# A change to a kernel

A Trainium2 kernel in raw Bass. Each change is traced through the code before it is run; then its result is given, and at the end why.

## The inputs

From the reference program:

~~~python
D_MODEL = 1024
BATCH = 1
SEQ = 256
DEPTH = 1
DEC_BATCH = 8
DEC_SEQ = 1
PAST_LEN = 1024
PAGE_SIZE = 128
CONV_WIDTH = D_MODEL // 4
CONV_K = 3
ATTN_HEAD_DIM = 64
ATTN_HEADS = (D_MODEL - CONV_WIDTH) // ATTN_HEAD_DIM
ATTN_WIDTH = ATTN_HEADS * ATTN_HEAD_DIM
D_MIX = CONV_WIDTH + ATTN_WIDTH
D_IN_PROJ = 3 * CONV_WIDTH + 3 * ATTN_WIDTH
DILATED_PATTERNS = ((128, 1), (512, 4), (2048, 16))
WINDOW_MAX = max(w for w, _ in DILATED_PATTERNS)
ATTN_SCALE = 1.0 / math.sqrt(ATTN_HEAD_DIM)
N_BUCKETS = 32
MAX_DISTANCE = WINDOW_MAX
MEM_TOKENS = 256
MEM_HEADS = 4
MEM_HEAD_DIM = D_MODEL // MEM_HEADS
MEM_WIDTH = MEM_HEADS * MEM_HEAD_DIM
MEM_SCALE = 1.0 / math.sqrt(MEM_HEAD_DIM)
N_EXPERTS = 32
TOP_K = 4
D_FF = D_MODEL
SWIGLU_LIMIT = 7.0
SWIGLU_ALPHA = 1.702
EXPERT_BLOCK = 128
LN_EPS = 1e-5
DEEPNORM_ALPHA = (2 * DEPTH) ** 0.25
DEEPNORM_BETA = (8 * DEPTH) ** -0.25
NEG_INF = -1e30
kernel_name = 'hymba_conv_dilated_attn_moe_decoder_step'
~~~

The reference program's inputs, by name, type and shape:

~~~text
x_prompt: float32 [1, 256, 1024]
x_sample: float32 [8, 1, 1024]
mem_prompt: float32 [1, 256, 1024]
cache_win_k: float32 [1, 8, 1024, 12, 64]
cache_win_v: float32 [1, 8, 1024, 12, 64]
state_conv: float32 [1, 8, 2, 256]
cache_mem_k: float32 [1, 8, 256, 4, 256]
cache_mem_v: float32 [1, 8, 256, 4, 256]
rel_bias_table: float32 [32, 12]
w_in: float32 [1, 1024, 3072]
w_conv: float32 [1, 3, 256]
w_out: float32 [1, 1024, 1024]
ln1_g: float32 [1, 1024]
ln1_b: float32 [1, 1024]
w_mem_q: float32 [1, 1024, 1024]
w_mem_k: float32 [1, 1024, 1024]
w_mem_v: float32 [1, 1024, 1024]
w_mem_o: float32 [1, 1024, 1024]
ln2_g: float32 [1, 1024]
ln2_b: float32 [1, 1024]
w_router: float32 [1, 1024, 32]
b_router: float32 [1, 32]
w_gate_up: float32 [1, 32, 1024, 2048]
b_gate_up: float32 [1, 32, 2048]
w_down: float32 [1, 32, 1024, 1024]
b_down: float32 [1, 32, 1024]
ln3_g: float32 [1, 1024]
ln3_b: float32 [1, 1024]
~~~

## The kernel

This version passes the check below. Parts that the changes do not touch are left out, as marked.

~~~python
import math
from contextlib import ExitStack
import numpy as np
import concourse.bass as bass
from concourse import mybir
F32 = mybir.dt.float32
BF16 = mybir.dt.bfloat16
F32R = mybir.dt.float32r
I32 = mybir.dt.int32
ALU = mybir.AluOpType
ACT = mybir.ActivationFunctionType
AX = mybir.AxisListType
P = 128
D = 1024
DC = D // P
NP_ = 256
NS = 8
T = NP_ + NS
TCH = [(0, P), (P, P), (2 * P, NS)]
CW = 256
H = 12
E = 64
AW = H * E
HP = H // 2
NPROJ = 3 * CW + 3 * AW
MH = 4
MT = 256
NX = 32
TOPK = 4
SLOTS = 64
# ... lines 31 to 37 left out
ROWB = (4, 0)
# ... lines 39 to 51 left out
    half = 16
# ... lines 53 to 63 left out
    parts["iota"] = np.tile(np.arange(1, SLOTS + 1), (P, 2))
    own = np.zeros((P, NS * H))
# ... lines 66 to 86 left out
    rows = lambda i: [("qb", i), ("wk", 2 * i), ("wk", 2 * i + 1)]
# ... lines 88 to 105 left out
def decoder_layer(nc, x_prompt, x_sample, mem_prompt, cache_win_k, cache_win_v, state_conv, cache_mem_k,
# ... lines 107 to 110 left out
    with ctx:
        def sem(name):
            return ctx.enter_context(nc.semaphore(name))
# ... lines 114 to 120 left out
        arena = ctx.enter_context(nc.sbuf_tensor("arena", [P, ARENA], F32))
# ... lines 122 to 125 left out
        nswi = ctx.enter_context(nc.sbuf_tensor("nswi", [1, 4], I32))
        ps = ctx.enter_context(nc.psum_tensor("ps", [P, 8, 512], F32))
        psf = ps[:, :, :].rearrange("p b n -> p (b n)")
# ... lines 129 to 137 left out
        def view(a, *dims):
            n = int(np.prod(dims))
            v = arena[:, a:a + n] if a < ARENA else late[:, a - ARENA:a - ARENA + n]
            if len(dims) == 2:
                return v.rearrange("p (a b) -> p a b", a=dims[0])
            if len(dims) == 3:
                return v.rearrange("p (a b c) -> p a b c", a=dims[0], b=dims[1])
            return v
        a_const = region(NCONST)
        cst = view(a_const, NCONST)
        def con(name):
            a, n = CONST_AT[name]
            return cst[:, a:a + n]
        ident = con("ident")
# ... lines 152 to 154 left out
        def tiny(n):
            a = cut[0]
            cut[0] += n
            assert cut[0] <= 700
            return small[:, a:a + n]
        a_xT = region(DC * T)
        xT = view(a_xT, DC, T)
        a_xh = region(3 * D)
        xh = view(a_xh, 3, D)
        a_bgu = region(2 * D)
        bgu3 = view(a_bgu, D).bitcast(BF16)
        xs3 = view(a_bgu + D, D // 2).bitcast(BF16)
# ... lines 167 to 209 left out
        gcol, bcol = ([par[:, 6 + DC * (2 * i + j):6 + DC * (2 * i + j) + DC] for i in range(2)] for j in range(2))
        par_rows = view(a_xh + D + 384, P)
        mx, nm, sm, rs = (tiny(4).rearrange("p (a b) -> p a b", a=2) for _ in range(4))
        ssm = tiny(8)
        stats = tiny(36).rearrange("p (t n) -> p t n", t=3)
        mv = tiny(6).rearrange("p (t n) -> p t n", t=3)
        rstd = tiny(6).rearrange("p (t n) -> p t n", t=3)
# ... lines 217 to 223 stand in the diff
        dself = tiny(H)
        pick_s = tiny(NS)
        mean_w = tiny(P)
        squares_s = tab8[:, 0:DC * NS].rearrange("p (c n) -> p c n", c=DC)
        sums_s = tab8[:, DC * NS:(DC + 2) * NS].rearrange("p (k n) -> p k n", k=2)
        part_s = xh[:, 2, :]
        x_s = xT[:, :, NP_:T]
        a_low = a_small + cut[0]
        tiny(P)
        beforeb, onesb = (arena[:, a_low + 64 * i:a_low + 64 * i + 64].bitcast(BF16) for i in range(2))
        one3 = tiny(NX)
        m0 = a_proj
        xTe = view(m0, DC, P)
# ... lines 237 to 240 left out
        actT = view(m0 + 3072, 4, P)
        yb = view(m0 + 3584, 2, 512)
        wr = view(m0 + 4608, DC, NX)
# ... lines 244 to 265 stand in the diff
        yo = view(a_tail, 3, D)
        landed = [sem(f"landed{s}") for s in range(RING)]
# ... lines 268 to 271 left out
        s_par = sem("s_par")
        s_late = sem("s_late")
# ... lines 274 to 276 left out
        s_kvst = sem("s_kvst")
# ... lines 278 to 294 left out
        s_bt = sem("s_bt")
        s_bt_out = sem("s_bt_out")
# ... lines 297 to 313 left out
        s_xs = sem("s_xs")
# ... lines 315 to 320 left out
        s_first = sem("s_first")
        s_yz = sem("s_yz")
# ... lines 323 to 325 left out
        s_sc = sem("s_sc")
# ... lines 327 to 352 left out
        s_sq = sem("s_sq")
        s_xh = sem("s_xh")
# ... lines 355 to 368 stand in the diff
        s_yo = sem("s_yo")
        s_g3d = sem("s_g3d")
        dve_own = sem("dve_own")
        e_sel = sem("e_sel")
        e_selg = sem("e_selg")
# ... lines 374 to 379 stand in the diff
        e_u2 = sem("e_u2")
        e_sig = sem("e_sig")
# ... lines 382 to 386 left out
        e_dn = sem("e_dn")
# ... lines 388 to 394 left out
        e_pos = sem("e_pos")
# ... lines 396 to 468 left out
        def by_unit(v):
            return v.rearrange("p (u s q) -> p u s q", u=DC // 2, s=2)
        def every_second(v):
            return v.rearrange("p (u q s) -> p u s q", u=DC // 2, s=2)
# ... lines 473 to 583 left out
        def _(pool):
# ... lines 585 to 589 left out
            nc.gpsimd.tensor_copy(tab8[0:NX + 1, :].rearrange("p (b h) -> p b h", b=NS),
                                  tab[0:NX + 1, :].unsqueeze(1).broadcast_to((NX + 1, NS, H))).then_inc(s_zero, 1)
            pool.dma_start(par_rows[0:6, :], w_conv[0].rearrange("k (c p) -> (k c) p", p=P)).then_inc(s_par, 16)
# ... lines 593 to 600 stand in the diff
            pool.wait_ge(s_bt_out, 1)
            pool.dma_start(scratch_bias, b_row[0:H, :].unsqueeze(1).broadcast_to((H, SHIFTS, 384))).then_inc(
# ... lines 603 to 644 left out
            pool.wait_ge(s_qscr, 32)
            for i in MEM_PAIRS:
# ... lines 647 to 660 stand in the diff
            nc.gpsimd.tensor_tensor(y1, y1, g3[:, 0, :], ALU.mult).then_inc(s_y1, 1)
            pool.wait_ge(s_y1, 1)
            nc.gpsimd.tensor_tensor(y1, y1, g3[:, 1, :], ALU.add).then_inc(s_y1, 1)
        @block.scalar
        def _(act):
# ... lines 666 to 732 left out
            def sample_exp(k, n, own_score):
# ... lines 734 to 736 left out
                if own_score:
                    nc.scalar.activation(es[0:n, 256:257], ssm[0:n, 0:1], ACT.Exp,
                                         bias=ssm[0:n, 2:3]).then_inc(s_sex, 1)
            def sample_av_out(k, width):
                for g in range(2):
                    act.wait_ge(s_sav, 2 * k + g + 1)
                    nc.scalar.copy(avs[:, g, 0:width], psf[:, 2048 + 1024 * g:2048 + 1024 * g + width]).then_inc(
                        s_sav_out, 1)
            def layer_norm(k):
# ... lines 746 to 756 stand in the diff
                    nc.scalar.activation(xT[:, c, 0:NP_], ps[:, 2 + c % 4, 0:NP_], ACT.Identity,
                                         bias=bcol[k][:, c:c + 1], scale=gcol[k][:, c:c + 1]).then_inc(s_lt_out, 1)
            def last_layer_norm():
                for i, t in enumerate(LORDER):
# ... lines 761 to 763 left out
                    if i == 0:
                        act.wait_ge(s_mr, 4 + 1)
                        nc.scalar.activation(yo[0:n, t, :], psf[0:n, 512 * LASTB[t]:512 * LASTB[t] + D],
                                             ACT.Identity, bias=mv[0:n, t, 1:2], scale=rstd[0:n, t, 1:2]).then_inc(
# ... lines 768 to 774 stand in the diff
                dense_out(n, mqT[:, n - 40, 0:NP_], NP_, 1.0 / 16)
            for h in range(H, H + MH + 2):
                if h < H + MH:
# ... lines 778 to 782 left out
                if h >= H + 2:
                    act.wait_ge(s_av, h - 1)
                    j = h - 2 - H
                    nc.scalar.copy(mixT[:, 2 * j:2 * j + 2, 0:NP_],
# ... lines 787 to 811 stand in the diff
                    nc.scalar.activation(sg_, g2, ACT.Sigmoid, scale=1.702).then_inc(e_sig, 1)
# ... lines 813 to 820 stand in the diff
                else:
                    nc.scalar.copy(yb, ps[:, 4:6, :]).then_inc(e_yb, 1)
            with act.Fori(0, pairs_but_one) as it:
# ... lines 824 to 827 left out
        def _(dve):
            own = [0]
            def link(ins):
                own[0] += 1
                ins.then_inc(dve_own, 1)
                dve.wait_ge(dve_own, own[0])
# ... lines 834 to 857 left out
            dve.wait_ge(s_bt, 1)
            nc.vector.tensor_copy(b_row[0:H, :], ps[0:H, 4, 0:384]).then_inc(s_bt_out, 1)
            nc.vector.tensor_copy(bsm, ps[:, 5, 0:2 * H].rearrange("p (c h) -> p c h", c=2)).then_inc(s_bt_out, 1)
# ... lines 861 to 866 stand in the diff
                nc.vector.tensor_copy(dst, psf[0:n, 512 * b:512 * b + width]).then_inc(s_nat_out, 1)
            def bias_rest(n, half, i):
# ... lines 869 to 891 left out
            link(nc.vector.tensor_tensor(pick_s, ident[:, 24:32], ident[:, 56:64], ALU.add))
            link(nc.vector.tensor_tensor(pick_s, pick_s, ident[:, 88:96], ALU.add))
# ... lines 894 to 900 stand in the diff
            nc.vector.tensor_copy(ur[:, :, 0:NS], u[:, :, NP_:T]).then_inc(s_conv, 1)
# ... lines 902 to 935 left out
            nc.vector.tensor_copy(beforeb, con("before")).then_inc(s_low, 1)
# ... lines 937 to 1008 left out
                    nc.vector.tensor_tensor(selfw[0:NS, 0:n], ps[0:NS, 6, 0:n], con("own")[0:NS, :],
                                            ALU.mult).then_inc(s_spT_out, 1)
# ... lines 1011 to 1046 left out
            def scale_of(k, i, t, shift):
# ... lines 1048 to 1050 left out
                if shift:
                    nc.vector.scalar_tensor_tensor(mv[0:n, t, 1:2], mv[0:n, t, 0:1], -1.0, rstd[0:n, t, 1:2],
                                                   ALU.mult, ALU.mult).then_inc(s_mr, 1)
            def layer_norm(k):
# ... lines 1055 to 1060 stand in the diff
                        nc.vector.tensor_copy(part_s[:, 512 * half:512 * half + 512], ps[:, 6 + half, :]).then_inc(
                            s_mqs_out, 1)
                for c in range(1, DC, 2):
                    dve.wait_ge(s_lt, DC * k + c + 1)
                    nc.vector.tensor_scalar(xT[:, c, 0:NP_], ps[:, 2 + c % 4, 0:NP_], gcol[k][:, c:c + 1],
                                            bcol[k][:, c:c + 1], ALU.mult, ALU.add).then_inc(s_lt_odd, 1)
            tokens = lambda v: v.unsqueeze(1).broadcast_to((P, DC, NS))
            channels = lambda v: v.unsqueeze(2).broadcast_to((P, DC, NS))
# ... lines 1069 to 1082 left out
            def sample_centred(k):
# ... lines 1084 to 1086 left out
                nc.vector.tensor_reduce(sums_s[:, 1, :], squares_s.rearrange("p c n -> p n c"), AX.X,
                                        ALU.add).then_inc(s_sx2, 1)
            def sample_variance(k):
                dve.wait_ge(s_sv, k + 1)
                nc.vector.tensor_scalar(sums_s[:, 0, :], ps[:, 6, 72:72 + NS], EPS, None, ALU.add).then_inc(s_sve, 1)
# ... lines 1092 to 1099 stand in the diff
                for i, t in enumerate(LORDER):
                    n = TCH[t][1]
# ... lines 1102 to 1136 left out
            residual(32, 7, 8)
            layer_norm(0)
# ... lines 1139 to 1144 stand in the diff
                b = h % 2
                dve.wait_ge(s_sc, h + 1)
                link(nc.vector.tensor_reduce(mx[:, b, :], ps[:, 4 + b, :].rearrange("p (c m) -> p c m", c=2), AX.X,
# ... lines 1148 to 1166 left out
            residual(48, 5, 7)
            sample_variance(1)
# ... lines 1169 to 1192 stand in the diff
            wide = lambda v: v.broadcast_to((P, 3, NX))
            own[0] += 2
            nc.vector.tensor_tensor(gtm, lgt, wide(top8[:, :, 3:4]), ALU.is_gt).then_inc(dve_own, 1)
# ... lines 1196 to 1198 left out
            for t in range(3):
                own[0] += 1
                nc.vector.tensor_tensor_scan(cum[:, t, :], con("ones")[:, 0:NX], eqm[:, t, :], left[:, t:t + 1],
# ... lines 1202 to 1270 stand in the diff
                dve.wait_ge(e_act, k + 1)
# ... lines 1272 to 1279 left out
            def add_scattered(n):
                dve.wait_ge(e_y_out, DC * n + 1)
                for c in range(DC):
                    dve.wait_ge(e_y, DC * n + (c + 1))
                    nc.vector.tensor_tensor(xT[:, c, :], xT[:, c, :], ps[:, 2 + c % 2, 0:T], ALU.add).then_inc(
                        e_y_out, 1)
# ... lines 1286 to 1293 stand in the diff
                nc.vector.tensor_copy(SelT[0:64, 1, :], ps[64:P, 3, 0:T]).then_inc(e_st_out, 1)
                nc.vector.tensor_copy(SelT[64:P, 1, :], ps[0:64, 3, 0:T]).then_inc(e_st_out, 1)
# ... lines 1296 to 1309 stand in the diff
        def _(pe):
            mm = nc.tensor.matmul
            tp = nc.tensor.transpose
# ... lines 1313 to 1319 left out
            for c in range(DC):
# ... lines 1321 to 1324 left out
                tp(ps[:, b, 0:P], x2[:, 0, cols], ident)
                tp(ps[:, b, P:2 * P], x2[:, 1, cols], ident)
# ... lines 1327 to 1333 stand in the diff
                        pe.wait_ge(s_mT_out, c - 3)
                    tp(ps[:, 4 + c % 4, 0:P], m2_[:, 0, P * c:P * c + P], ident)
                    tp(ps[:, 4 + c % 4, P:2 * P], m2_[:, 1, P * c:P * c + P], ident).then_inc(s_mT, 1)
            def small_turns():
# ... lines 1338 to 1343 left out
                for c in range(2):
                    mm(ps[:, 5, c * H:(c + 1) * H], oh[:, 384 + c * P:384 + (c + 1) * P], tb, start=True, stop=True)
                mm(ps[0:NS * H, 5, 32:33], tab8[0:NX + 1, :], oh[:, 640:641], start=True, stop=True)
                for c in range(2):
# ... lines 1348 to 1354 stand in the diff
            def dense_half(what, i, tiles, behind=None):
                arrived(pe, (what, i))
                w = quarters((what, i))
                count = len(tiles)
                n0 = TILE0[what] + count * (i // 2)
                for j in range(count):
                    n = n0 + j
                    if i % 2 == 0 and n >= 4:
                        pe.wait_ge(s_dn_out, n - 3)
                    out, lhs, rhs = tiles[j]
                    for k in range(4):
                        kk = 4 * (i % 2) + k
                        ins = mm(out(n), lhs(w, k, kk), rhs(w, k, kk), start=(kk == 0), stop=(kk == 7))
                    if i % 2:
                        ins.then_inc(s_dn, 1)
                    if i % 2 == 0 and j == count - 1:
                        ins.then_inc(s_half, 1)
                    if behind and j in behind:
                        behind[j]()
# ... lines 1374 to 1535 left out
            def sample_means(k):
                pe.wait_ge(s_mw, 1)
                pe.wait_ge(s_sx, k + 1)
                mm(ps[:, 6, 64:64 + NS], mean_w, sums_s[:, 0, :], start=True, stop=True).then_inc(s_sm, 1)
# ... lines 1540 to 1567 stand in the diff
                for i in range(4):
                    arrived(pe, ("wmq", i))
# ... lines 1570 to 1638 left out
                    ins.then_inc(s_av, 1)
            pe.wait_ge(s_av_out, H + MH)
# ... lines 1641 to 1677 stand in the diff
                    for t in range(2):
# ... lines 1679 to 1701 stand in the diff
                        w, x = bgu3[0:3 * NX, :], selE[0:3 * NX, a, :]
                    for gu in range(2):
                        for j in range(2):
                            ins = mm(ps[64 * j:64 * j + 64, 6 * a + gu, :], x,
                                     w[:, D * gu + 512 * j:D * gu + 512 * j + 512], start=(c < 0), stop=(c == 7),
                                     skip_group_check=True)
# ... lines 1708 to 1732 left out
            def down(r, k, behind=None):
                for i in range(4):
                    item_arrived(pe, r, ITEM_AT[k, 8 + i])
                    w = expert_slot(ITEM_AT[k, 8 + i]).rearrange("p (k n) -> p k n", k=2)
                    for kk in range(2):
                        m = 2 * i + kk
                        x = actT[:, m % 4, 64 * (m // 4):64 * (m // 4) + 64]
                        for j in range(2):
                            half = j if k % 2 == 0 else 1 - j
# ... lines 1742 to 1745 left out
                        behind()
            def scatter(it, c):
# ... lines 1748 to 1754 stand in the diff
                    pe.wait_ge(e_at_out, 2 * it + 1)
# ... lines 1756 to 1775 left out
            def pair(r, j, last=False):
                it = 2 * r + j
                pe.wait_ge(e_gx_out, it + 1)
                pe.wait_ge(e_sb, it + 1)
                pe.wait_ge(e_u2, 2 * it + 1)
                def sum_first():
                    pe.wait_ge(e_u2, 2 * it + 3)
                    for half in range(2):
                        sum_turned(0, half)
                gate_up(r, 2 * j, it)
                gate_up(r, 2 * j + 1, it, last)
                pe.wait_ge(e_at_out, 2 * it + 2)
                down(r, 2 * j, sum_first if last else None)
                pe.wait_ge(e_act, 2 * it + 3)
                turn_act()
                if not last:
                    pe.wait_ge(e_u2, 2 * it + 3)
                    pe.wait_ge(e_sel, it + 2)
                    gather()
                pe.wait_ge(e_at_out, 2 * it + 3)
                if last:
                    sum_turned(1, 0)
                down(r, 2 * j + 1)
# ... lines 1799 to 1834 left out
~~~

## The check

Each version is built for the chip and then run in the instruction-level simulator with its race detector on. The run must end, and the outputs must be finite and agree with the reference within bounds. A version can fail by a data race, a semaphore race, a deadlock, NaN or inf, wrong values, a read of memory that it has not written, or a refusal by the build. The simulator fills memory that was never written with NaN and refuses most reads of bytes that still belong to an earlier tile. The race detector takes semaphore waits and drains, with what follows from them, as order. Queue order serves between TensorE's matmuls and transposes, except in the row-tile case below; on another engine it does not order a compute instruction's write after an earlier compute instruction's read, whatever the distance. It also counts as data races, when nothing orders them, two engines on one PSUM bank and 32-partition quadrant, reads included; two matmuls from different row tiles of one tiling mode into one bank and quadrant; and two Pool instructions in which different Q7 cores both read or both write the same 16 partitions, the cores being counted from each operand's start partition. A wait on an engine's compute instruction covers its earlier compute instructions. Most reads of SBUF or PSUM bytes last written under another tensor's name are refused, padding included.

## Change 1, to the kernel above

~~~diff
--- before.py
+++ after.py
@@ -217,7 +217,8 @@
         tab = tiny(H)
         tab8 = tiny(NS * H)
         bsm = tiny(2 * H).rearrange("p (c h) -> p c h", c=2)
-        brc = tiny(1)
+        brow = tiny(NX)
+        gather_gb = tiny(2 * DC).rearrange("p (i c) -> p i c", i=2)
         bself = tiny(1)
         warm = tiny(2)
         sself = tiny(1)
@@ -244,22 +245,23 @@
         g3 = view(m0 + 4864, 2, D)
         m1 = m0 + 4864 + 2 * D
         assert m1 + 768 + 2 * T + 2 * SLOTS <= a_mix + DC * T
-        Sel = view(m1, 3 * SLOTS).bitcast(BF16).rearrange("p (t a s) -> p t a s", t=3, a=2)
+        Sel = view(m1, 2 * SLOTS).bitcast(BF16).rearrange("p (t a s) -> p t a s", t=2, a=2)
+        SelS = view(m1 + 192, 2, SLOTS)
         SelG = view(m1 + 384, 3, 2, SLOTS)
         SelT = view(m1 + 768, 2, T)
         selE = view(m1 + 768 + 2 * T, SLOTS).bitcast(BF16).rearrange("p (a s) -> p a s", a=2)
         x3 = view(a_xh, 3 * D).bitcast(BF16).rearrange("p (t k n) -> p t k n", t=2, k=3)
-        rest = view(m0 + 1024, 2, D)
-        rest_s = view(m0, D)
-        mid_s = view(a_bgu + D + D // 2, D // 2).bitcast(BF16)
+        xh2 = view(m0 + 1024, 2, D)
+        rest = view(m0, D)
+        xs_rows = view(a_bgu + D, D)
         m2 = a_vnat
         lgt, gtm, eqm, cum, posm, gat, rex = (view(m2 + 96 * i, 3, NX) for i in (0, 1, 2, 3, 5, 6, 7))
         msk = view(m2 + 384, 48).bitcast(BF16).rearrange("p (t e) -> p t e", t=3)
-        lgTs = view(m2 + 768, T)
+        minus = view(m2 + 1072, P // 2).bitcast(BF16)
         top8 = view(m2 + 768 + T, 3, 8)
         left, rsum = (view(m2 + 792 + T + 3 * i, 3) for i in range(2))
         cmax, over, lim4 = view(m2 + 798 + T, 1), view(m2 + 799 + T, 1), view(m2 + 800 + T, 4)
-        assert 804 + T <= 2 * AW
+        assert 804 + T <= 1072 and 1072 + P // 2 <= 2 * AW
         assert a_lg == a_memv + 2048
         extra = [view(a, 2048) for a in (a_memv, a_lg, a_memT, a_tail + D)]
         extra_whole = view(a_memv, 4096)
@@ -355,14 +357,18 @@
         s_lt = sem("s_lt")
         s_lt_out = sem("s_lt_out")
         s_lt_odd = sem("s_lt_odd")
-        s_x2 = sem("s_x2")
-        s_x1 = sem("s_x1")
-        s_xr = sem("s_xr")
-        s_x2b = sem("s_x2b")
-        s_x3 = sem("s_x3")
         s_xz = sem("s_xz")
+        s_xhs = sem("s_xhs")
+        s_srow = sem("s_srow")
+        s_srow_out = sem("s_srow_out")
+        s_rts = sem("s_rts")
         s_rt = sem("s_rt")
-        s_rt_out = sem("s_rt_out")
+        s_cnt = sem("s_cnt")
+        s_route = sem("s_route")
+        s_three = sem("s_three")
+        s_less = sem("s_less")
+        s_gatT_out = sem("s_gatT_out")
+        s_split = sem("s_split")
         s_gex = sem("s_gex")
         s_low = sem("s_low")
         s_nsw = sem("s_nsw")
@@ -374,6 +380,7 @@
         e_sb = sem("e_sb")
         e_gx = sem("e_gx")
         e_gx_out = sem("e_gx_out")
+        e_gx_odd = sem("e_gx_odd")
         e_wu = sem("e_wu")
         e_gu = sem("e_gu")
         e_g2 = sem("e_g2")
@@ -593,8 +600,7 @@
             for i, v in enumerate((ln1_g, ln1_b, ln2_g, ln2_b)):
                 pool.dma_start(par_rows[6 + DC * i:6 + DC * i + DC, :], v[0].rearrange("(c p) -> c p", p=P)).then_inc(
                     s_par, 16)
-            with nc.allow_non_contiguous_dma(reason="one router bias per row"):
-                pool.dma_start(brc[0:NX, :], b_router[0].rearrange("(e a) -> e a", a=1)).then_inc(s_par, 16)
+            pool.dma_start(brow, b_router.broadcast_to((P, NX))).then_inc(s_par, 16)
             for i in range(3):
                 pool.dma_start(bgu_f[NX * i:NX * i + NX, :], b_gate_up[0]).then_inc(s_bgu, 16)
             pool.dma_start(o_sconv[0, :, 0, :], state_conv[0, :, 1, :]).then_inc(s_stored, 16)
@@ -647,14 +653,25 @@
                 spread("mqb", scratch_mq, D, i, s_mq[i])
             pool.wait_ge(s_kvst, 96)
             pool.dma_start(wr, w_router[0].rearrange("(c p) e -> p c e", p=P)).then_inc(s_late, 16)
+            for tl in (lgt, posm):
+                nc.gpsimd.memset(tl, 0.0).then_inc(s_low, 1)
+            pool.wait_ge(s_sc, H + MH)
+            nc.gpsimd.memset(yb, 0.0).then_inc(s_yz, 1)
+            pool.wait_ge(s_yz, 1)
+            pool.dma_start(yb[0:NX], b_down[0].rearrange("e (h n) -> e h n", h=2)).then_inc(s_first, 16)
             pool.wait_ge(s_dn, 56)
             pool.dma_start(g3[:, 0, :], ln3_g.broadcast_to((P, D))).then_inc(s_g3, 16)
             pool.dma_start(g3[:, 1, :], ln3_b.broadcast_to((P, D))).then_inc(s_g3, 16)
-            pool.wait_ge(s_yz, 1)
-            pool.dma_start(yb[0:NX], b_down[0].rearrange("e (h n) -> e h n", h=2)).then_inc(s_first, 16)
-            for t in range(2):
-                pool.wait_ge(s_x2b, t + 1)
-                nc.gpsimd.tensor_tensor(x3[:, t, 2, :], rest[:, t, :], x3[:, t, 1, :], ALU.subtract).then_inc(s_x3, 1)
+            nc.gpsimd.memset(SelT, 0.0).then_inc(s_yz, 1)
+            hi0 = by_unit(x3[:, 0, 0, :])
+            pool.wait_ge(s_xh, 3)
+            nc.gpsimd.tensor_copy(hi0, every_second(xh2[:, 0, :])).then_inc(s_split, 1)
+            pool.wait_ge(s_split, 1)
+            nc.gpsimd.tensor_tensor(by_unit(rest), every_second(xh2[:, 0, :]), hi0, ALU.subtract).then_inc(s_split, 1)
+            pool.wait_ge(s_split, 2)
+            nc.gpsimd.tensor_copy(x3[:, 0, 1, :], rest).then_inc(s_split, 1)
+            pool.wait_ge(s_split, 3)
+            nc.gpsimd.tensor_tensor(x3[:, 0, 2, :], rest, x3[:, 0, 1, :], ALU.subtract).then_inc(s_split, 1)
             y1 = yo[:, LORDER[0], :]
             pool.wait_ge(s_g3, 32)
             pool.wait_ge(s_xh, 5)
@@ -746,11 +763,17 @@
                 nc.scalar.activation(warm[:, k:k + 1], con("ones")[:, 0:1], ACT.Sqrt)
                 act.wait_ge(s_sve, k + 1)
                 nc.scalar.activation(sums_s[:, 0, :], sums_s[:, 0, :], ACT.Sqrt).then_inc(s_svq, 1)
+                if k == 1:
+                    act.wait_ge(s_srow, 1)
+                    act.wait_ge(s_xz, 1)
+                    nc.scalar.copy(by_unit(xs_rows[0:NS, :]), every_second(psf[0:NS, 3072:3072 + D])).then_inc(
+                        s_srow_out, 1)
+                rows_of = (xh, xh2)[k]
                 for t in range(2):
                     act.wait_ge(s_var, 2 * k + t + 1)
                     nc.scalar.activation(rstd[:, t, 0:1], rstd[:, t, 0:1], ACT.Sqrt).then_inc(s_sq, 1)
                     act.wait_ge(s_mr, 2 * k + t + 1)
-                    nc.scalar.activation(xh[:, t, :], psf[:, 512 * ROWB[t]:512 * ROWB[t] + D], ACT.Identity,
+                    nc.scalar.activation(rows_of[:, t, :], psf[:, 512 * ROWB[t]:512 * ROWB[t] + D], ACT.Identity,
                                          bias=mv[:, t, 1:2], scale=rstd[:, t, 1:2]).then_inc(s_xh, 1)
                 for c in range(0, DC, 2):
                     act.wait_ge(s_lt, DC * k + c + 1)
@@ -768,7 +791,7 @@
                                                  s_xh, 1)
             sample_exp(0, NS * H, True)
             sample_av_out(0, AW)
-            act.wait_ge(s_bt_out, 5)
+            act.wait_ge(s_bt_out, 6)
             act.wait_ge(s_mst, 32)
             layer_norm(0)
             for n in range(40, 48):
@@ -787,25 +810,25 @@
                                    ps[:, 7, :].rearrange("p (c n) -> p c n", c=2)).then_inc(s_av_out, 1)
             sample_av_out(1, D)
             layer_norm(1)
-            for t, (_, n) in enumerate(TCH):
-                act.wait_ge(s_x2, t + 1)
-                b = (4, 6, 2)[t]
-                if t == 0:
-                    act.wait_ge(s_xz, 1)
-                nc.scalar.copy(by_unit(x3[:, t, 0, :] if t < 2 else xs3[0:n, :]),
-                               every_second(psf[0:n, 512 * b:512 * b + D])).then_inc(s_x1, 1)
-            for t, (_, n) in enumerate(TCH):
-                act.wait_ge(s_xr, t + 1)
-                nc.scalar.copy(x3[:, t, 1, :] if t < 2 else mid_s[0:n, :],
-                               rest[:, t, :] if t < 2 else rest_s[0:n, :]).then_inc(s_x2b, 1)
-            act.wait_ge(s_rt_out, 3)
+            rest1 = psf[:, 512 * ROWB[1]:512 * ROWB[1] + D]
+            nc.scalar.copy(by_unit(x3[:, 1, 0, :]), every_second(xh2[:, 1, :])).then_inc(s_three, 1)
+            act.wait_ge(s_less, 1)
+            nc.scalar.copy(x3[:, 1, 1, :], rest1).then_inc(s_three, 1)
+            act.wait_ge(s_less, 2)
+            nc.scalar.copy(x3[:, 1, 2, :], rest1).then_inc(s_three, 1)
+            act.wait_ge(s_route, 2)
             nc.scalar.activation(rex, rex, ACT.Exp).then_inc(s_gex, 1)
+            def x_scaled(n):
+                act.wait_ge(e_gx, n)
+                for c in range(4):
+                    ins = nc.scalar.activation(xTe[:, c, :], ps[:, 6, P * c:P * c + P], ACT.Identity,
+                                               bias=gather_gb[:, 1, c:c + 1], scale=gather_gb[:, 0, c:c + 1])
+                ins.then_inc(e_gx_out, 1)
             act.wait_ge(s_nsw, 4)
             act.sem_inc(e_yb, 1)
             act.sem_inc(e_at_out, 1)
             pairs_but_one = act.value_load(nswi[0:1, 3:4], min_val=15, max_val=79)
-            act.wait_ge(e_gx, 1)
-            nc.scalar.copy(xTe, ps[:, 6:8, :].rearrange("p b (c n) -> p (b c) n", n=P)).then_inc(e_gx_out, 1)
+            x_scaled(1)
             def pair(it, last=False):
                 for a in range(2):
                     act.wait_ge(e_g2, 2 * it + (a + 1))
@@ -813,8 +836,7 @@
                     act.wait_ge(e_at, 2 * it + (a + 2))
                     nc.scalar.copy(actT, ps[:, 2, :].rearrange("p (q n) -> p q n", q=4)).then_inc(e_at_out, 1)
                 if not last:
-                    act.wait_ge(e_gx, it + 2)
-                    nc.scalar.copy(xTe, ps[:, 6:8, :].rearrange("p b (c n) -> p (b c) n", n=P)).then_inc(e_gx_out, 1)
+                    x_scaled(2 * it + 3)
                 act.wait_ge(e_dn, 2 * it + 2)
                 if last:
                     nc.scalar.copy(yb[:, 0, :], ps[:, 4, :]).then_inc(e_yb, 1)
@@ -861,6 +883,8 @@
             nc.vector.tensor_copy(bself[0:NS * H, :], ps[0:NS * H, 5, 32:33]).then_inc(s_bt_out, 1)
             nc.vector.tensor_copy(stT, ps[:, 6, 0:32].rearrange("p (c n) -> p c n", c=2)).then_inc(s_bt_out, 1)
             nc.vector.tensor_copy(par, ps[:, 6, 32:32 + 6 + 4 * DC]).then_inc(s_bt_out, 1)
+            nc.vector.tensor_copy(gather_gb, ps[:, 6, 96:96 + 2 * DC].rearrange("p (i c) -> p i c", i=2)).then_inc(
+                s_bt_out, 1)
             def rows_out(k, dst, n, width):
                 b = NATB[k]
                 dve.wait_ge(s_nat, k + 1)
@@ -894,7 +918,7 @@
             nc.vector.tensor_tensor(pick_s, pick_s, ident[:, 120:128], ALU.add).then_inc(s_pick, 1)
             dve.wait_ge(s_dn_out, 6)
             dve.wait_ge(s_par, 16 * 6)
-            dve.wait_ge(s_bt_out, 5)
+            dve.wait_ge(s_bt_out, 6)
             u = proj[:, GC0:GC0 + 2, :]
             link(nc.vector.tensor_tensor(u, u, proj[:, HH0:HH0 + 2, :], ALU.mult))
             low_parts(12, 13)
@@ -1055,6 +1079,11 @@
                 stats_of(k, 0, 0, ROWB[0])
                 stats_of(k, 1, 1, ROWB[1], lambda: scale_of(k, 0, 0, True))
                 scale_of(k, 1, 1, True)
+                if k == 1:
+                    dve.wait_ge(s_low, 5)
+                    dve.wait_ge(s_rts, 1)
+                    link(nc.vector.tensor_tensor(lgt[0:NS, 2, :], ps[0:NS, 6, 2 * NX:3 * NX], brow[0:NS, :], ALU.add))
+                    link(nc.vector.max(top8[:, 2, :], lgt[:, 2, :]))
                 if k == 0:
                     dve.wait_ge(s_mqs, 1)
                     for half in range(2):
@@ -1092,8 +1121,9 @@
             def sample_scaled(k):
                 dve.wait_ge(s_svq, k + 1)
                 link(nc.vector.reciprocal(sums_s[:, 0, :], sums_s[:, 0, :]))
-                link(nc.vector.tensor_tensor(x_s, x_s, tokens(sums_s[:, 0, :]), ALU.mult))
-                link(nc.vector.tensor_tensor(x_s, x_s, channels(gcol[k]), ALU.mult))
+                nc.vector.tensor_tensor(squares_s, x_s, tokens(sums_s[:, 0, :]), ALU.mult).then_inc(s_xhs, 1)
+                dve.wait_ge(s_xhs, k + 1)
+                link(nc.vector.tensor_tensor(x_s, squares_s, channels(gcol[k]), ALU.mult))
                 nc.vector.tensor_tensor(x_s, x_s, channels(bcol[k]), ALU.add).then_inc(s_xs, 1)
             def last_layer_norm():
                 dve.wait_ge(s_g3, 32)
@@ -1139,6 +1169,8 @@
             dve.wait_ge(s_nat, 8)
             nc.vector.tensor_scalar(qs_nat[0:NS, :], psf[0:NS, 3072:3072 + D], 1.0 / 16, None, ALU.mult).then_inc(
                 s_nat_out, 1)
+            dve.wait_ge(s_kvst, 96)
+            nc.vector.tensor_scalar(minus, ident, -1.0, None, ALU.mult).then_inc(s_low, 1)
             for b in KEYS_IN_TURN[:KEYS_FIRST]:
                 key_scores(b)
             def mem_head_max(h):
@@ -1169,24 +1201,10 @@
             sample_scaled(1)
             residual(48, 7, 8)
             layer_norm(1)
-            dve.wait_ge(s_kvst, 96)
-            for tl in (lgt, posm, gat, SelT, yb):
-                ins = nc.vector.memset(tl, 0.0)
-                if tl is not yb:
-                    own[0] += 1
-                    ins.then_inc(dve_own, 1)
-            ins.then_inc(s_yz, 1)
-            dve.wait_ge(dve_own, own[0])
             dve.wait_ge(s_rt, 1)
-            nc.vector.tensor_scalar(lgTs[0:NX, :], ps[0:NX, 0, 0:T], brc[0:NX, :], None, ALU.add).then_inc(
-                s_rt_out, 1)
-            dve.wait_ge(s_rt, 2)
-            own[0] += 2
-            nc.vector.tensor_copy(lgt[:, 0:2, :], ps[:, 1, 0:2 * NX].rearrange("p (t e) -> p t e", t=2)).then_inc(
-                dve_own, 1)
-            nc.vector.tensor_copy(lgt[0:NS, 2, :], ps[0:NS, 1, 2 * NX:3 * NX]).then_inc(dve_own, 1)
-            dve.wait_ge(dve_own, own[0])
-            for t in range(3):
+            link(nc.vector.tensor_tensor(lgt[:, 0:2, :], ps[:, 6, 0:2 * NX].rearrange("p (t e) -> p t e", t=2),
+                                         brow.unsqueeze(1).broadcast_to((P, 2, NX)), ALU.add))
+            for t in range(2):
                 own[0] += 1
                 nc.vector.max(top8[:, t, :], lgt[:, t, :]).then_inc(dve_own, 1)
             dve.wait_ge(dve_own, own[0])
@@ -1202,69 +1220,64 @@
                                              ALU.mult, ALU.add).then_inc(dve_own, 1)
             dve.wait_ge(dve_own, own[0])
             link(nc.vector.scalar_tensor_tensor(cum, cum, float(TOPK), eqm, ALU.is_le, ALU.mult))
-            nc.vector.tensor_tensor(msk, cum, gtm, ALU.add).then_inc(s_rt_out, 1)
-            nc.vector.tensor_tensor(rex, lgt, wide(top8[:, :, 0:1]), ALU.subtract).then_inc(s_rt_out, 1)
-            def rest_of(t):
-                n = TCH[t][1]
-                b = (4, 6, 2)[t]
-                dve.wait_ge(s_x1, t + 1)
-                nc.vector.tensor_tensor(by_unit(rest[:, t, :] if t < 2 else rest_s[0:n, :]),
-                                        every_second(psf[0:n, 512 * b:512 * b + D]),
-                                        by_unit(x3[:, t, 0, :] if t < 2 else xs3[0:n, :]),
-                                        ALU.subtract).then_inc(s_xr, 1)
-            rest_of(0)
-            dve.wait_ge(s_rt_out, 2)
-            dve.wait_ge(s_rt, 3)
+            nc.vector.tensor_tensor(msk, cum, gtm, ALU.add).then_inc(s_route, 1)
+            nc.vector.tensor_tensor(rex, lgt, wide(top8[:, :, 0:1]), ALU.subtract).then_inc(s_route, 1)
+            dve.wait_ge(s_route, 1)
+            dve.wait_ge(s_cnt, 1)
             own[0] += 2
-            nc.vector.scalar_tensor_tensor(posm[:, 0:2, :], ps[:, 1, 128:192].rearrange("p (t e) -> p t e", t=2),
+            nc.vector.scalar_tensor_tensor(posm[:, 0:2, :], ps[:, 4, 0:2 * NX].rearrange("p (t e) -> p t e", t=2),
                                            1.0, msk[:, 0:2, :], ALU.add, ALU.mult).then_inc(dve_own, 1)
-            nc.vector.scalar_tensor_tensor(posm[0:NS, 2:3, :], ps[0:NS, 1, 192:224].unsqueeze(1), 1.0,
+            nc.vector.scalar_tensor_tensor(posm[0:NS, 2:3, :], ps[0:NS, 4, 2 * NX:3 * NX].unsqueeze(1), 1.0,
                                            msk[0:NS, 2:3, :], ALU.add, ALU.mult).then_inc(dve_own, 1)
             dve.wait_ge(dve_own, own[0])
-            for k in (1, 2):
-                own[0] += 1
-                nc.vector.tensor_copy(posm[32 * k:32 * k + NS, 2, :], posm[0:NS, 2, :]).then_inc(dve_own, 1)
-            dve.wait_ge(dve_own, own[0])
-            four = (P, 3, 2, SLOTS)
-            iota4 = con("iota").rearrange("p (a s) -> p a s", a=2).unsqueeze(1).broadcast_to(four)
+            four = (P, 2, 2, SLOTS)
+            iota = con("iota").rearrange("p (a s) -> p a s", a=2)
+            iota4 = iota.unsqueeze(1).broadcast_to(four)
+            few = (NS, 2, SLOTS)
             def select(q):
-                nc.vector.tensor_tensor(Sel, iota4, posm[:, :, bass.ds(q, 2)].unsqueeze(3).broadcast_to(four),
+                nc.vector.tensor_tensor(SelS[0:NS], iota[0:NS], posm[0:NS, 2, bass.ds(q, 2)].unsqueeze(2).broadcast_to(
+                    few), ALU.is_equal)
+                nc.vector.tensor_tensor(Sel, iota4, posm[:, 0:2, bass.ds(q, 2)].unsqueeze(3).broadcast_to(four),
                                         ALU.is_equal).then_inc(e_sel, 1)
             def pick_biases(q):
                 nc.vector.tensor_copy(selE[0:3 * NX], one3[0:3 * NX, bass.ds(q, 2)].unsqueeze(2).broadcast_to(
                     (3 * NX, 2, SLOTS))).then_inc(e_sb, 1)
             def advance(q, n):
                 dve.wait_ge(e_sel, n)
-                nc.vector.tensor_tensor(SelG, Sel, gat[:, :, bass.ds(q, 2)].unsqueeze(3).broadcast_to(four),
+                nc.vector.tensor_tensor(SelG[0:NS, 2], SelS[0:NS], gat[0:NS, 2, bass.ds(q, 2)].unsqueeze(
+                    2).broadcast_to(few), ALU.mult)
+                nc.vector.tensor_tensor(SelG[:, 0:2], Sel, gat[:, 0:2, bass.ds(q, 2)].unsqueeze(3).broadcast_to(four),
                                         ALU.mult).then_inc(e_selg, 1)
                 nc.vector.tensor_scalar(posm[:, :, bass.ds(q, 2)], posm[:, :, bass.ds(q, 2)], -float(SLOTS), None,
                                         ALU.add).then_inc(e_pos, 1)
+            def x_scaled(n):
+                dve.wait_ge(e_gx, n)
+                for c in range(4, DC):
+                    ins = nc.vector.tensor_scalar(xTe[:, c, :], ps[:, 7, P * (c - 4):P * (c - 4) + P],
+                                                  gather_gb[:, 0, c:c + 1], gather_gb[:, 1, c:c + 1], ALU.mult,
+                                                  ALU.add)
+                ins.then_inc(e_gx_odd, 1)
             select(0)
-            rest_of(1)
-            rest_of(2)
-            link(nc.vector.tensor_reduce(cmax[0:1, :], ps[0:1, 1, 224:256], AX.X, ALU.max))
+            pick_biases(0)
+            link(nc.vector.tensor_reduce(cmax[0:1, :], ps[0:1, 4, 96:96 + NX], AX.X, ALU.max))
             link(nc.vector.tensor_scalar(lim4[0:1, :], con("limit")[0:1, :], cmax[0:1, :], None, ALU.is_lt))
             link(nc.vector.tensor_reduce(over[0:1, :], lim4[0:1, :], AX.X, ALU.add))
             for i, (per, at0) in enumerate(((16.0, 16.0), (8.0, 8.0), (8.0, 7.0), (16.0, 15.0))):
                 nc.vector.tensor_scalar(nswi[0:1, i:i + 1], over[0:1, :], per, at0, ALU.mult, ALU.add).then_inc(
                     s_nsw, 1)
-            pick_biases(0)
-            dve.wait_ge(s_x2b, 3)
-            nc.vector.tensor_copy(xs3[32:32 + NS, :], mid_s[0:NS, :]).then_inc(s_x3, 1)
-            nc.vector.tensor_tensor(xs3[64:64 + NS, :], rest_s[0:NS, :], mid_s[0:NS, :], ALU.subtract).then_inc(
-                s_x3, 1)
+            x_scaled(2)
             dve.wait_ge(s_gex, 1)
             link(nc.vector.tensor_tensor(rex, rex, msk, ALU.mult))
             link(nc.vector.tensor_reduce(rsum, rex, AX.X, ALU.add))
             link(nc.vector.reciprocal(rsum, rsum))
-            nc.vector.tensor_tensor(gat, rex, wide(rsum.unsqueeze(2)), ALU.mult).then_inc(s_rt_out, 1)
-            dve.wait_ge(s_rt_out, 4)
+            nc.vector.tensor_tensor(gat, rex, wide(rsum.unsqueeze(2)), ALU.mult).then_inc(s_route, 1)
+            dve.wait_ge(s_route, 3)
             advance(0, 1)
-            dve.wait_ge(s_x2, 3)
             nc.vector.tensor_scalar(xT, xT, ALPHA, None, ALU.mult).then_inc(s_alpha, 1)
-            dve.wait_ge(s_rt, 4)
+            dve.wait_ge(s_cnt, 2)
+            dve.wait_ge(s_yz, 2)
             for half in range(2):
-                nc.vector.tensor_copy(SelT[0:NX, half, :], ps[0:NX, 3, 0:T]).then_inc(s_rt_out, 1)
+                nc.vector.tensor_copy(SelT[0:NX, half, :], ps[0:NX, 3, 0:T]).then_inc(s_gatT_out, 1)
             def clamp(k, b):
                 dve.wait_ge(e_gu, k + 1)
                 nc.vector.tensor_scalar(g2, ps[:, b, :], 7.0, None, ALU.min).then_inc(e_g2, 1)
@@ -1286,8 +1299,8 @@
             dve.wait_ge(s_alpha, 1)
             for first in (e_u2, e_st_out, e_act, e_y_out):
                 dve.sem_inc(first, 1)
-            pairs = dve.value_load(nswi[0:1, 0:1], min_val=16, max_val=80)
-            with dve.Fori(0, pairs) as it:
+            pairs_but_one = dve.value_load(nswi[0:1, 3:4], min_val=15, max_val=79)
+            def pair(it, last=False):
                 add_scattered(it)
                 dve.wait_ge(e_st, it + 1)
                 nc.vector.tensor_copy(SelT[:, 0, :], ps[:, 3, 0:T]).then_inc(e_st_out, 1)
@@ -1296,14 +1309,21 @@
                 clamp(2 * it, 0)
                 swiglu(2 * it)
                 q = ((it + 1) % 16) * 2
-                dve.wait_ge(e_pos, it + 1)
-                dve.wait_ge(e_selg, it + 1)
-                select(q)
-                advance(q, it + 2)
+                if not last:
+                    dve.wait_ge(e_pos, it + 1)
+                    dve.wait_ge(e_selg, it + 1)
+                    select(q)
+                    advance(q, it + 2)
                 clamp(2 * it + 1, 6)
-                pick_biases(q)
+                if not last:
+                    pick_biases(q)
                 swiglu(2 * it + 1)
-            dve.wait_ge(e_dn, 2 * pairs)
+                if not last:
+                    x_scaled(2 * it + 4)
+            with dve.Fori(0, pairs_but_one) as it:
+                pair(it)
+            pair(pairs_but_one, last=True)
+            dve.wait_ge(e_dn, 2 * pairs_but_one + 2)
             nc.vector.tensor_copy(yb[:, 1, :], ps[:, 5, :]).then_inc(s_yb_last, 1)
             last_layer_norm()
         @block.tensor
@@ -1327,7 +1347,7 @@
                 tp(ps[:, b, NP_:T], xh[0:NS, 2, cols], ident[0:NS, 0:NS]).then_inc(s_xT, 1)
             def turn_memory():
                 arrived(pe, ("mp", 0))
-                pe.wait_ge(s_bt_out, 5)
+                pe.wait_ge(s_bt_out, 6)
                 m2_ = halves(("mp", 0))
                 for c in range(DC):
                     if c >= 4:
@@ -1348,7 +1368,16 @@
                     tp(ps[:, 6, 16 * c:16 * c + 16], xh[0:2 * NS, 0, P * c:P * c + P], ident[0:2 * NS, 0:2 * NS])
                 pe.wait_ge(s_par, 16 * 6)
                 n_par = 6 + 4 * DC
-                tp(ps[:, 6, 32:32 + n_par], par_rows[0:n_par, :], ident[0:n_par, 0:n_par]).then_inc(s_bt, 1)
+                tp(ps[:, 6, 32:32 + n_par], par_rows[0:n_par, :], ident[0:n_par, 0:n_par])
+                every = par_rows[0:n_par, :].rearrange("p (q s) -> p s q", s=2)
+                for i in range(2):
+                    row = 6 + DC * (2 + i)
+                    to = ps[:, 6, 96 + DC * i:96 + DC * i + DC].rearrange("p (u s) -> p s u", s=2)
+                    for j in range(2):
+                        of_row = ident[0:n_par, row:row + DC].rearrange("p (u j) -> p j u", j=2)[:, j, :]
+                        for s in range(2):
+                            ins = mm(to[64 * j:64 * j + 64, s, :], every[:, s, :], of_row, start=True, stop=True)
+                ins.then_inc(s_bt, 1)
             def stay_awake(n, out):
                 for _ in range(n):
                     mm(out, ident, ident, start=True, stop=True)
@@ -1540,28 +1569,53 @@
             def sample_squares(k):
                 pe.wait_ge(s_sx2, k + 1)
                 mm(ps[:, 6, 72:72 + NS], mean_w, sums_s[:, 1, :], start=True, stop=True).then_inc(s_sv, 1)
-            def layer_norm(k, meanwhile=None):
+            def sample_rows():
+                pe.wait_ge(s_xhs, 2)
+                for c in range(DC):
+                    ins = tp(psf[0:NS, 3072 + P * c:3072 + P * c + P], squares_s[:, c, :], ident)
+                ins.then_inc(s_srow, 1)
+            def sample_logits():
+                pe.wait_ge(s_xs, 2)
+                pe.wait_ge(s_srow_out, 1)
+                pe.wait_ge(s_late, 16)
+                for c in range(DC):
+                    ins = mm(ps[0:NS, 6, 2 * NX:3 * NX], x_s[:, c, :], wr[:, c, :], start=(c == 0), stop=(c == DC - 1),
+                             skip_group_check=True)
+                ins.then_inc(s_rts, 1)
+                stay_awake(6, ps[:, 7, 0:P])
+            def logits_of(c):
+                for t in range(2):
+                    ins = mm(ps[:, 6, NX * t:NX * t + NX], xT[:, c, P * t:P * t + P], wr[:, c, :], start=(c == 0),
+                             stop=(c == DC - 1), skip_group_check=True)
+                return ins
+            def layer_norm(k, meanwhile):
                 pe.wait_ge(s_dn_out, 40 if k == 0 else 56)
                 for t in range(2):
                     b = ROWB[t]
                     for c in range(DC):
                         ins = tp(psf[:, 512 * b + P * c:512 * b + P * c + P], xT[:, c, P * t:P * t + P], ident)
                     ins.then_inc(s_ln, 1)
-                if meanwhile:
-                    meanwhile()
+                meanwhile()
+                rows_of = (xh, xh2)[k]
                 for t in range(2):
                     pe.wait_ge(s_xh, 2 * k + t + 1)
                     for c in range(4):
-                        ins = tp(ps[:, 2 + c, P * t:P * t + P], xh[:, t, P * c:P * c + P], ident)
+                        ins = tp(ps[:, 2 + c, P * t:P * t + P], rows_of[:, t, P * c:P * c + P], ident)
                         if t == 1:
                             ins.then_inc(s_lt, 1)
                 for c in range(4, DC):
                     pe.wait_ge(s_lt_odd if c % 2 else s_lt_out, 4 * k + (c - 4) // 2 + 1)
                     for t in range(2):
-                        ins = tp(ps[:, 2 + c % 4, P * t:P * t + P], xh[:, t, P * c:P * c + P], ident)
+                        ins = tp(ps[:, 2 + c % 4, P * t:P * t + P], rows_of[:, t, P * c:P * c + P], ident)
                     ins.then_inc(s_lt, 1)
-                pe.wait_ge(s_lt_out, 4 * k + 4)
-                pe.wait_ge(s_lt_odd, 4 * k + 4)
+                    if k == 1:
+                        logits_of(c - 4)
+                for c in range(4, DC):
+                    pe.wait_ge(s_lt_odd if c % 2 else s_lt_out, 4 * k + c // 2 + 1)
+                    if k == 1:
+                        ins = logits_of(c)
+                if k == 1:
+                    ins.then_inc(s_rt, 1)
             def sample_queries():
                 pe.wait_ge(s_xs, 1)
                 pe.wait_ge(s_svq, 1)
@@ -1641,37 +1695,35 @@
             dense_half("wmo", 1, out_columns, {0: lambda: sample_values(1, MH, "mv", D),
                                                3: lambda: sample_values_turned(1, D)})
             dense_half("wmo", 2, out_columns, {1: lambda: sample_dense(1, "wmo"), 3: lambda: sample_columns(1)})
-            dense_half("wmo", 3, out_columns, {0: lambda: sample_means(1), 2: lambda: sample_squares(1)})
-            layer_norm(1)
-            pe.wait_ge(s_xs, 2)
-            pe.wait_ge(s_late, 16)
-            for c in range(DC):
-                ins = mm(ps[0:NX, 0, 0:T], wr[:, c, :], xT[:, c, :], start=(c == 0), stop=(c == 7))
-            ins.then_inc(s_rt, 1)
-            def x2_rows(t):
-                (t0, n), b = TCH[t], (4, 6, 2)[t]
-                for c in range(DC):
-                    ins = tp(psf[0:n, 512 * b + P * c:512 * b + P * c + P], xT[:, c, t0:t0 + n], ident)
-                ins.then_inc(s_x2, 1)
-            x2_rows(0)
-            pe.wait_ge(s_rt_out, 1)
-            for t, (t0, n) in enumerate(TCH):
-                ins = tp(ps[0:n, 1, NX * t:NX * t + NX], lgTs[0:NX, t0:t0 + n], ident[0:NX, 0:NX])
-            ins.then_inc(s_rt, 1)
-            x2_rows(1)
-            x2_rows(2)
-            stay_awake(8, ps[:, 0, 384:512])
-            pe.wait_ge(s_rt_out, 2)
-            pe.wait_ge(s_low, 2)
+            dense_half("wmo", 3, out_columns, {0: lambda: sample_means(1), 1: lambda: sample_squares(1),
+                                               2: sample_rows})
+            layer_norm(1, sample_logits)
+            rest1 = [ps[:, ROWB[1] + j, :] for j in range(2)]
+            pe.wait_ge(s_low, 5)
+            for j in range(2):
+                rows = every_second(xh2[:, 1, :])[:, 2 * j:2 * j + 2]
+                mm(rest1[j], ident, rows, start=True, stop=False, skip_group_check=True)
+            pe.wait_ge(s_three, 1)
+            for j in range(2):
+                ins = mm(rest1[j], minus, x3[:, 1, 0, 512 * j:512 * j + 512], start=False, stop=True,
+                         skip_group_check=True)
+            ins.then_inc(s_less, 1)
+            pe.wait_ge(s_route, 1)
+            pe.wait_ge(s_low, 5)
             for t, (t0, n) in enumerate(TCH):
                 for c in range(t + 1):
                     m = TCH[c][1]
                     w = (beforeb if c == t else onesb)[0:m, 0:n]
-                    mm(ps[0:n, 1, 128 + NX * t:128 + NX * t + NX], w, msk[0:m, c, :], start=(c == 0), stop=(c == t))
+                    mm(ps[0:n, 4, NX * t:NX * t + NX], w, msk[0:m, c, :], start=(c == 0), stop=(c == t))
             for c in range(3):
                 m = TCH[c][1]
-                ins = mm(ps[0:1, 1, 224:256], onesb[0:m, 0:1], msk[0:m, c, :], start=(c == 0), stop=(c == 2))
-            ins.then_inc(s_rt, 1)
+                ins = mm(ps[0:1, 4, 96:96 + NX], onesb[0:m, 0:1], msk[0:m, c, :], start=(c == 0), stop=(c == 2))
+            ins.then_inc(s_cnt, 1)
+            pe.wait_ge(s_three, 2)
+            for j in range(2):
+                ins = mm(rest1[j], minus, x3[:, 1, 1, 512 * j:512 * j + 512], start=False, stop=True,
+                         skip_group_check=True)
+            ins.then_inc(s_less, 1)
             def gather():
                 for c in range(DC):
                     out = ps[:, 6 + c // 4, P * (c % 4):P * (c % 4) + P]
@@ -1679,23 +1731,26 @@
                         for k in range(3):
                             mm(out, x3[:, t, k, P * c:P * c + P], Sel[:, t].rearrange("p a s -> p (a s)"),
                                start=(t == 0 and k == 0), stop=False)
-                    ins = mm(out, xs3[0:64 + NS, P * c:P * c + P], Sel[0:64 + NS, 2].rearrange("p a s -> p (a s)"),
+                    ins = mm(out, xs_rows[0:NS, P * c:P * c + P], SelS[0:NS].rearrange("p a s -> p (a s)"),
                              start=False, stop=True)
-                ins.then_inc(e_gx, 1)
-            pe.wait_ge(s_xr, 3)
-            pe.wait_ge(s_x3, 4)
+                    if c % 4 == 3:
+                        ins.then_inc(e_gx, 1)
+            pe.wait_ge(s_split, 4)
+            pe.wait_ge(s_three, 3)
             pe.wait_ge(e_sel, 1)
             gather()
-            pe.wait_ge(s_rt_out, 4)
+            pe.wait_ge(s_route, 3)
             for t, (t0, n) in enumerate(TCH):
                 ins = tp(ps[0:NX, 3, t0:t0 + n], gat[0:n, t, :], ident[0:n, 0:n])
-            ins.then_inc(s_rt, 1)
+            ins.then_inc(s_cnt, 1)
             pe.wait_ge(s_nsw, 4)
             def gate_up(r, k, it, last=False):
                 a = k % 2
                 for c in range(-1, 8):
                     if c >= 0:
                         m = ITEM_AT[k, c]
+                        if a == 0 and c == 4:
+                            pe.wait_ge(e_gx_odd, it + 1)
                         item_arrived(pe, r, m)
                         w, x = expert_slot(m), xTe[:, c, SLOTS * a:SLOTS * a + SLOTS]
                     else:
@@ -1748,7 +1803,7 @@
                 half = c // 4
                 if c == 0:
                     pe.wait_ge(s_first, 16)
-                    pe.wait_ge(s_rt_out, 6)
+                    pe.wait_ge(s_gatT_out, 2)
                     pe.wait_ge(s_alpha, 1)
                     pe.wait_ge(e_yb, it + 1)
                     pe.wait_ge(e_st_out, 3 * it + 1)
~~~

### Trace

1. Hunks in order.
   - Small tiles: `brc` goes; `brow` (32) and `gather_gb` (16) come.
   - Views: `Sel` drops to two chunks. `SelS`, `xh2`, `xs_rows` and `minus` are new, and `rest` becomes `view(m0, D)`; `lgTs`, `rest_s` and `mid_s` go.
   - Semaphores: `s_x2`, `s_x1`, `s_xr`, `s_x2b`, `s_x3` and `s_rt_out` are replaced by `s_xhs`, `s_srow`, `s_srow_out`, `s_rts`, `s_cnt`, `s_route`, `s_three`, `s_less`, `s_gatT_out`, `s_split` and `e_gx_odd`.
   - Pool: bias broadcast DMA, memsets of `lgt`, `posm`, `yb` and `SelT`, and the split of row chunk 0.
   - ACT: sample row copy from banks 6 and 7, rows into `xh2`, split of chunk 1, half of the scaled `xTe`.
   - DVE: `gather_gb` copy, sample logits inside `layer_norm(1)`, `minus`, routing from banks 6 and 4, the other half of `xTe`, last pair peeled.
   - PE: permuted parameter matmuls in bank 6, `sample_rows`, `sample_logits`, `logits_of`, `rest1` in banks 0 and 1, counts in bank 4, gather with two increments.

2. Small tiles grow by 47 columns under `assert cut[0] <= 700`. Visible pieces, with `par` at 38 and `stT` at 32, come to about 634; the rest is left out. `s_par` still totals six DMAs, 96, which matches `16 * 6`. `s_bt_out` gains one increment, and the three printed waits moved from 5 to 6.

3. Are the permuted gains right? The matmul gives `gather_gb[64j+q, i, 2u+s] = par_rows[row+2u+j, 2q+s]`, which is channel 256u+128j+2q+s. `by_unit`/`every_second` put source 256u+2q'+s into chunk 2u+s, partition q'. With q' = 64j+q the two agree. Rows 22 and 30 are `ln2_g` and `ln2_b`. Operands start at partition 0, outputs at 0 or 64, columns 96..111 of bank 6 are apart from 0..69, and `s_bt` on the last matmul covers them all. Closed.

4. Early Pool writes into `a_vnat`. `lgt` and `posm` follow `s_kvst` 96 and `s_qscr` 32; `qs_nat`, a source of those stores, is written after `s_nat` 8. `yb` is cleared after `s_sc` 16. `SelT` lies at m0+7680..8208, inside the mix area, and is cleared after `s_dn` 56, the last dense tile. `s_low` totals 2 + 1 + 2 = 5, and the waits ask for all 5. `s_yz` reaches 2, and DVE waits for 2. Closed.

5. Does `sample_rows` deadlock? In `wmo` half 3, n runs 52..55. After j=2, `s_dn` is 55, which is what `residual(48, 5, 7)` needs. DVE then does `sample_variance(1)` and `sample_scaled(1)`, whose `s_xhs` reaches 2 before `residual(48, 7, 8)`. ACT supplies `s_svq` before its wait on `s_srow`. `sample_squares` at j=1 needs `sample_centred(1)`; its call is in left-out lines. No cycle appears in the printed lines.

6. Banks 6 and 7 around the samples. `sample_rows` writes `psf[0:NS, 3072:4096]`. ACT copies it out with `s_srow_out`, and `sample_logits` waits `pe.wait_ge(s_srow_out, 1)` before writing bank 6, columns 64..95. That handover is ordered. `stay_awake(6, ps[:, 7, 0:P])` touches bank 7 after the same wait.

7. Who frees bank 6 after the sample logits? DVE, in `layer_norm(1)`, runs `stats_of`, then `scale_of(k, 1, 1, True)` (which raises `s_mr` to 4), and only then `dve.wait_ge(s_low, 5)`, `dve.wait_ge(s_rts, 1)` and the read of `ps[0:NS, 6, 2 * NX:3 * NX]`. The next PE write to bank 6 is `logits_of(0)`, to `ps[:, 6, 0:32]` and `[32:64]`, all four quadrants.
   PE's waits before that write are `s_xh` 3 and 4, then at c=4 `pe.wait_ge(s_lt_out, 5)`. `s_xh` 4 follows `s_mr` 4, issued before the DVE read. `s_lt_out` 5 is ACT's evacuation of chunk 0, which waits for `s_lt` 9 from PE. None carries the completion of the DVE read. The first PE wait that covers it is `s_lt_odd` 5 at c=5, since DVE evacuates odd chunks after the read. By then `logits_of(0)` has been issued.
   Could different columns excuse it? The Trainium skill's PSUM page says a TensorE write and a VectorE read in one bank and 32-partition quadrant collide even at disjoint columns. Both touch bank 6, quadrant 0. `s_rts` orders the sample matmul before the read, not the read before the later matmul. This does not close: an unordered PE write against a DVE read.

8. Accumulation inside `logits_of`. At c=0, t=0 uses `start=True` on columns 0..31, then t=1 uses `start=True` on columns 32..63 of the same bank and quadrants. The skill's PSUM page says a starting matmul clears the written-bits of the whole 2 KiB bank over its quadrants. So t=0's bits are clear, and its c=1 matmul with `start=False` overwrites the c=0 product. Tokens 0..127 get logits from chunks 1..7 only, finite but wrong, so top-4 choices and gates change. `skip_group_check=True` only silences a check. The expert groups interleaved in `gate_up` use partitions 0..63 and 64..127, separate quadrants, so they do not share this fault. The sample group is complete before either start, and its data is not erased.

9. `rest1` uses one bank per j (0 and 1) with one start each. ACT and the later `start=False` matmuls alternate through `s_three` and `s_less`; the count matmuls are in bank 4. ACT's row copy from banks 0 and 1 is done at `s_xh` 4, before PE reuses them. Count writes to bank 4 follow the final waits `s_lt_out` 8 and `s_lt_odd` 8. Closed.

10. Loop counts. `e_gx` rises by 2 per gather: ACT waits for 1, then 2it+3; DVE for 2, then 2it+4. At it=0 these are 3 and 4, the second gather's two halves. `e_gx_odd` is 1 before the loop and it+2 after trip it, so `gate_up`'s wait for it+1 holds; the last pair needs pairs_but_one+1. The peeled DVE pair skips `select`, `advance` and `pick_biases`, which nothing later needs. Closed.

11. Weighing. Two faults remain, both in the new bank 6 router logits. The missing order between DVE's sample read and PE's `logits_of(0)` holds on every schedule for a detector that counts only waits, and it is met during layer norm 1. The lost chunk 0 product would show only when outputs are compared. The forecast is a data race on PSUM bank 6, with wrong values behind it.

Verdict before the run: it fails with a data race (chance of passing: 6 in 100).

### Result

The version failed with a data race.

~~~text
PsumBankConflict: PSUM bank conflict (core 0): PE WRITE(ps) and the earlier DVE READ(ps) both use PSUM bank 6, partitions 0-31, and nothing orders them: the earlier instruction is DVE instruction #484 and engine PE is only synchronized with DVE instructions through #483.
Prior Instruction I-2000 : DVE TensorTensor wait:S[s_rts]>=1 out=[dt.float32@late_set+64:[[8704, 8], [1, 32]]] in=[dt.float32@ps_set+3136:[[4096, 8], [1, 32]], dt.float32@arena_set+1547:[[19886, 8], [1, 32]]] op=AluOpType.add  update:S[dve_own]++1
Current Instruction I-3999 :  PE Matmult out=[dt.float32@ps_set+3072:[[4096, 128], [1, 32]]] in=[dt.float32@arena_set+13793:[[19886, 128], [1, 32]], dt.float32@arena_set+1953:[[19886, 128], [1, 128]]] start_tensor_calc=True stop_tensor_calc=False tile_size=(128, 128) tile_position=(0, 0) 
~~~

## Trying a fix

Step 7 found this: DVE #484, reading `ps_set+3136`, is its sample-logit add; PE's `Matmult` at `ps_set+3072` is `logits_of(0)`, synchronized only through #483. The add must signal PE; `s_rts` can carry that. Step 8's second start in bank 6 also needs mending: only t=0 may start.

~~~diff
--- before.py
+++ after.py
@@ -1083,5 +1083,7 @@
                     dve.wait_ge(s_low, 5)
                     dve.wait_ge(s_rts, 1)
-                    link(nc.vector.tensor_tensor(lgt[0:NS, 2, :], ps[0:NS, 6, 2 * NX:3 * NX], brow[0:NS, :], ALU.add))
+                    nc.vector.tensor_tensor(lgt[0:NS, 2, :], ps[0:NS, 6, 2 * NX:3 * NX], brow[0:NS, :],
+                                            ALU.add).then_inc(s_rts, 1)
+                    dve.wait_ge(s_rts, 2)
                     link(nc.vector.max(top8[:, 2, :], lgt[:, 2, :]))
                 if k == 0:
@@ -1585,7 +1587,9 @@
                 stay_awake(6, ps[:, 7, 0:P])
             def logits_of(c):
+                if c == 0:
+                    pe.wait_ge(s_rts, 2)
                 for t in range(2):
-                    ins = mm(ps[:, 6, NX * t:NX * t + NX], xT[:, c, P * t:P * t + P], wr[:, c, :], start=(c == 0),
-                             stop=(c == DC - 1), skip_group_check=True)
+                    ins = mm(ps[:, 6, NX * t:NX * t + NX], xT[:, c, P * t:P * t + P], wr[:, c, :],
+                             start=(c == 0 and t == 0), stop=(c == DC - 1), skip_group_check=True)
                 return ins
             def layer_norm(k, meanwhile):
~~~

PE raises `s_rts` to 1, DVE's add raises it to 2, and `logits_of(0)` waits for 2, so the read precedes the write. DVE needs nothing PE issues later, so no cycle arises. One start clears bank 6's bits; t=1 then overwrites its own clear columns and both groups add from c=1. Gathering, peeled pairs and left-out users of the new layouts were never reached and remain the risk, though the printed counts agree. Chance of passing: 77 in 100.

The patched version passed the check.

The run confirms that the build, race detector and comparison accept both edits together; the patched version was not run on a chip. The patch cures the race: DVE's increment follows its read, and PE waits for it before `logits_of(0)`. It gives up the overlap of that read with the first router matmul; another bank for the sample logits would avoid the wait only if PE wrote nothing to its quadrant 0 until DVE's read was done. The start edit was not tested alone.

## Why change 1 failed

Two engines may not be unordered on one PSUM bank and 32-partition quadrant, whatever the columns; the check's text and the Trainium skill's PSUM page give this rule. The page measures `PSUM_COLLISION` and wrong reads when such accesses overlap, so a chip could be harmed too. Before the change, PE wrote the counts beside the logits in bank 1 only after `pe.wait_ge(s_rt_out, 2)`, which followed DVE's copies of them. The prompt and sample logits then shared one accumulation group, with a single start.

The trace in hindsight. The forecast was right. Step 7 decided it, and its count of waits agrees with the message.

Step 8's second fault was not reached by the failing run, and its effect was not run. The patched version does not have it, since it uses `start=(c == 0 and t == 0)`. Step 2's total and step 5's `sample_centred(1)` call rested on left-out lines; the patched version passing settles both for the simulator.

To carry over. When a small result is moved into a PSUM bank and quadrant that another group will soon write, find the exact wait by which the writing engine learns that the reader has finished, and check that it stands before the first write, whatever the columns. When two accumulation groups interleave in one bank and quadrant, only the first matmul there may carry `start`.
